# A change to a kernel

A Trainium2 kernel in Tile. Each change is traced through the code before it is run; then its result is given, and at the end why.

## The inputs

From the reference program:

~~~python
D_MODEL = 1024
BATCH = 1
SEQ = 512
DEPTH = 1
HG_WIDTH = D_MODEL // 2
HG_HEAD_DIM = 128
HG_HEADS = HG_WIDTH // HG_HEAD_DIM
ML_WIDTH = D_MODEL - HG_WIDTH
ML_V_DIM = 128
ML_HEADS = ML_WIDTH // ML_V_DIM
ML_QK_DIM = ML_V_DIM // 2
D_MIX = HG_WIDTH + ML_WIDTH
CONV_WIDTH = 4
D_FF = 2816
CHUNK = 64
EPS = 1e-6
SPLIT_SIZES = (HG_WIDTH, HG_WIDTH, HG_WIDTH, HG_WIDTH,
               ML_HEADS * ML_QK_DIM, ML_HEADS * ML_QK_DIM,
               ML_WIDTH, ML_WIDTH,
               ML_HEADS, ML_HEADS)
D_IN = 4 * HG_WIDTH + 2 * ML_HEADS * ML_QK_DIM + 2 * ML_WIDTH + 2 * ML_HEADS
kernel_name = "hymba_hgrn2_mlstm_macaron_sandwich"
_drawn_inputs = setup_inputs
def setup_inputs(seed: int = 0) -> dict:
    key = jax.random.key(seed)
    ks = jax.random.split(key, 16)
    nrm = jax.random.normal
    gate_bias = jnp.concatenate([
        0.1 * nrm(ks[8], (DEPTH, ML_HEADS)),
        jnp.linspace(3.0, 6.0, ML_HEADS)[None, :] + 0.1 * nrm(ks[9], (DEPTH, ML_HEADS))], axis=-1)
    return {
        "x": nrm(ks[0], (BATCH, SEQ, D_MODEL), jnp.float32),
        "norm_pre": 1.0 + 0.05 * nrm(ks[1], (DEPTH, 3, D_MODEL)),
        "norm_post": 1.0 + 0.05 * nrm(ks[2], (DEPTH, 3, D_MODEL)),
        "ffn1_w_in": nrm(ks[3], (DEPTH, D_MODEL, 2 * D_FF)) * D_MODEL ** -0.5,
        "ffn1_w_out": nrm(ks[4], (DEPTH, D_FF, D_MODEL)) * D_FF ** -0.5,
        "w_mix_in": nrm(ks[5], (DEPTH, D_MODEL, D_IN)) * D_MODEL ** -0.5,
        "conv_w": nrm(ks[6], (DEPTH, CONV_WIDTH, 2 * ML_HEADS * ML_QK_DIM)) * CONV_WIDTH ** -0.5,
        "conv_b": 0.02 * nrm(ks[7], (DEPTH, 2 * ML_HEADS * ML_QK_DIM)),
        "mlstm_gate_bias": gate_bias,
        "hgrn_lb_logits": 0.5 * nrm(ks[10], (DEPTH + 1, HG_WIDTH)),
        "hgrn_norm": 1.0 + 0.05 * nrm(ks[11], (DEPTH, HG_WIDTH)),
        "mlstm_norm": 1.0 + 0.05 * nrm(ks[12], (DEPTH, ML_WIDTH)),
        "w_mix_out": nrm(ks[13], (DEPTH, D_MIX, D_MODEL)) * D_MIX ** -0.5,
        "ffn2_w_in": nrm(ks[14], (DEPTH, D_MODEL, 2 * D_FF)) * D_MODEL ** -0.5,
        "ffn2_w_out": nrm(ks[15], (DEPTH, D_FF, D_MODEL)) * D_FF ** -0.5,
    }
def setup_inputs(seed=0):
    import zlib
    import numpy as np
    out = dict(_drawn_inputs(seed))
    spreads = {}
    factors = {'conv_b': 4.876}
    for name, (base, spread) in spreads.items():
        noise = np.random.default_rng([zlib.crc32(name.encode()), seed]).standard_normal(out[name].shape)
        drawn = base * np.exp(spread * noise) if base else spread * noise
        out[name] = __import__('jax').numpy.asarray(drawn.astype(out[name].dtype))
    for name, factor in factors.items():
        out[name] = (out[name] * factor).astype(out[name].dtype)
    return out
~~~

## The kernel

This version passes the check below. Parts that the changes do not touch are left out, as marked.

~~~python
from collections import deque
from contextlib import ExitStack, contextmanager
import concourse.bass as bass
import concourse.tile as tile
from concourse import mybir
from concourse.masks import make_identity
F32 = mybir.dt.float32
F32R = mybir.dt.float32r
AF = mybir.ActivationFunctionType
ALU = mybir.AluOpType
PSUM = bass.MemoryType.PSUM
P = 128
T = 512
D = 1024
FF = 2816
NT = T // P
ND = D // P
NF = FF // P
EPS = 1e-6
RAW, WBUF, PAD, LATE, NEAR = 3, 4, 128, 112, 48
PAIRS = NF // 2
HALF = T // 2
KH = ND // 2
FILL = (6, 5, 2, 2)
NH = 4
W = 512
HQ, HF, HI, HG, MQ, MV, MO, MG = 0, 512, 1024, 1536, 2048, 2560, 3072, 3584
LEVELS = (1, 64, 32, 16, 8, 4, 2)
TINY = 1e-37
I32 = mybir.dt.int32
HEAD = 3
HEADS = [("c1", 0), ("c3", 0), ("c2", 0), ("c4", 0), ("p1", 1), ("e1", 0), ("e3", 0)]
HEADS += [("e2", 0), ("p1", 2), ("p2", 1), ("e4", 0), ("p2", 2)]
ORDER = HEADS + [(p, 1) for p in ("p7", "p5", "p3", "p6")] + [("p5", 2), ("p7", 2), ("p3", 2), ("p4", 1), ("p6", 2)]
# ... lines 35 to 40 left out
    def __init__(self, key, src, a, b, ring="raw", depth=3, ahead=3, group=None):
        self.key, self.src, self.a, self.b, self.ring, self.depth, self.ahead = key, src, a, b, ring, depth, ahead
        self.group = group
class Item:
    def __init__(self, key, loads, rows=None, adds=(), dst=None):
        self.key, self.loads, self.rows, self.adds, self.dst = key, loads, rows, adds, dst
        self.reads = {key, *(k for pair in adds for k in pair)}
class Layer:
    def __init__(self, ctx, tc, aps):
# ... lines 50 to 52 left out
        pool = lambda name, **kw: ctx.enter_context(tc.tile_pool(name=name, bufs=1, **kw))
# ... lines 54 to 56 left out
        self.ident = self.cp.tile([P, P], F32, name="ident")
        make_identity(nc, self.ident)
        self.nhalf = self.cp.tile([P, 8], F32, name="nhalf")
        nc.gpsimd.memset(self.nhalf, -0.5)
        self.xs = self.cp.tile([P, NT, D], F32, name="xs")
        self.xq = [self.cp.tile([P, 2, KH, HALF], F32R, name=f"xq{n}") for n in range(4)]
        self.prm = self.cp.tile([P, 36], F32, name="prm")
    def nm(self, s):
        self.uid += 1
        return f"{s}_{self.uid}"
    def ps(self):
        return self.psp.tile([P, 512], F32, tag="ps", bufs=8, name=self.nm("ps"))
    def col(self, n=1):
        return self.sp.tile([P, n], F32, tag=f"col{n}", bufs={1: 12}.get(n, 4), name=self.nm("col"))
    def gain(self, tag, row):
        g = self.cp.tile([P, D], F32, tag=tag, bufs=1, name=self.nm(tag))
        self.nc.sync.dma_start(g, row.broadcast_to([P, D]))
        return g
    def gain_pe(self, tag, row):
        nc = self.nc
        g = self.cp.tile([P, D], F32, tag=tag, bufs=1, name=self.nm(tag))
        r = self.hf[0:1, 14:16, :].rearrange("p a t -> p (a t)")
        nc.sync.dma_start(r, row)
        one = self.st("one", P)[:1]
# ... lines 81 to 83 left out
        for h in range(2):
            ps = self.ps()
            v = slice(512 * h, 512 * h + 512)
            nc.tensor.matmul(ps, one, r[:, v], start=True, stop=True)
            nc.vector.tensor_copy(g[:, v], ps)
        return g
    def spin(self, n):
        for _ in range(n):
            self.nc.tensor.matmul(self.spare[:, :P], self.ident, self.ident, start=True, stop=True)
    def mm3(self, ps, sh, sl, mh, ml, start, stop, **kw):
        mm = self.nc.tensor.matmul
        mm(ps, sh, mh, start=start, stop=False, **kw)
        mm(ps, sh, ml, start=False, stop=False, **kw)
        mm(ps, sl, mh, start=False, stop=stop, **kw)
    def xop(self, k, part, t0, t1):
        q = self.xq[2 * (t0 // HALF) + k // KH]
        return q[:, part, k % KH, t0 % HALF : (t1 - 1) % HALF + 1]
    def weights(self, items):
# ... lines 102 to 113 left out
        for ld in order:
# ... lines 115 to 119 left out
            if ld.group is not None:
                latest[ld.group] = max(latest.get(ld.group, -1), at)
        for ld in order:
            self.due.setdefault(ats[ld] if ld.group is None else latest[ld.group], []).append(ld)
        self.first = {key: n[0] for key, n in users.items()}
        self.raw = {}
    def load_due(self, n):
        lds = self.due.pop(n, ())
        for ld in lds:
            pool = self.wp if ld.ring == "raw" else self.hpool
            self.raw[ld.key] = pool.tile([P, ld.a, ld.b], F32, tag=ld.ring, bufs=ld.depth, name=self.nm(ld.ring))
        for ld in sorted(lds, key=lambda ld: self.first[ld.key]):
            self.load(ld)
    def start_loads(self):
        lds = self.due[-1]
        self.due[-1] = []
        load, self.load = self.load, lambda ld: None
        self.due[-1] = lds
        self.load_due(-1)
        self.load = load
        return deque(sorted(lds, key=lambda ld: self.first[ld.key]))
    def load(self, ld):
        self.nc.sync.dma_start(self.raw[ld.key], ld.src)
    def split(self):
# ... lines 144 to 146 left out
        _, a, b = raw.shape
        if it.dst:
            w = it.dst()
        else:
            if self.wt is None:
                self.wt = self.wp.tile([P, 2 * D * WBUF + PAD], F32R, name="w")
            taken = {(n, late) for n, late, _ in self.slot.values()}
            fit = [(n, late) for late in (True, False) for n in self.free if (n - 1 if late else n + 1, not late) not in taken]
            n, late = next(f for f in fit if not f[1] or (it.key[0] == "mix" and b == 512))
            self.free.remove(n)
            o = PAD + 2 * D * n - 16 * late
# ... lines 158 to 181 left out
    def both(self, w):
        return w if isinstance(w, tuple) else (w[:, 0], w[:, 1])
    def place(self, t, a, late=False):
        o = LATE if late else 0
        return t[:, o : o + 2 * D].rearrange("p (b k t) -> p b k t", b=2, k=a)
    def feed(self, most=WBUF):
        while self.items and self.alive + sum(not own for _, own in self.ready) < most:
            for _ in self.split():
                pass
    def pull(self, feed=True):
        if feed:
            self.feed()
        w, own = self.ready.popleft()
        self.alive += not own
        return w
    def drop(self, w):
        self.alive -= 1
        self.free.append(self.slot.pop(id(w))[0])
    def rpow(self, ss, a, b):
        nc = self.nc
        n = ss.shape[1]
        m, r = self.col(n), self.col(n)
        nc.gpsimd.tensor_scalar(m, ss, a, b, op0=ALU.mult, op1=ALU.add)
        nc.gpsimd.tensor_tensor(r, m, self.nhalf[:, :n], op=ALU.pow)
        return r
    def turn(self, src, h):
        pt = self.ps()
        for c in range(4):
            k = 4 * h + c
            self.nc.tensor.transpose(pt[:, c * P : (c + 1) * P], src[:, k * P : (k + 1) * P], self.ident)
        return pt.rearrange("p (c t) -> p c t", c=4)
    def two(self, dst, i, src):
        v = slice((i % 2) * P, (i % 2 + 1) * P)
        self.nc.scalar.copy(dst[:, 0, :, v], src)
        self.nc.vector.tensor_tensor(dst[:, 1, :, v], src, dst[:, 0, :, v].bitcast(F32), op=ALU.subtract)
    def to_t(self, i, src, halves=(0, 1)):
        for h in halves:
            self.two(self.xq[2 * (i // 2) + h], i, self.turn(src, h))
    def part(self, i, h, src):
        pv = self.turn(src, h)
        v = slice(i * P, (i + 1) * P)
        dst = self.xq[h][:, :, :, v]
        yield
        self.nc.scalar.copy(dst[:, 0], pv)
        yield
        self.nc.vector.tensor_tensor(dst[:, 1], pv, dst[:, 0].bitcast(F32), op=ALU.subtract)
        yield
        self.nc.scalar.copy(self.xf[h][:, :, v], pv)
        yield
# ... lines 231 to 240 left out
        a21, two = self.left["e1"], self.left["e2"]
# ... lines 242 to 263 left out
    def to_s(self, i, src):
        if i < 2:
            for h in range(2):
                g = self.part(i, h, src)
                for _ in range(3):
                    next(g)
                self.copies.append(g)
        else:
            self.gs.append(self.sums(i, src))
            next(self.gs[-1])
    def junk(self):
        return self.sp.tile([P, 512], F32, tag="junk", bufs=1, name=self.nm("junk"))
    def rms(self, halves, scale=1.0):
        nc = self.nc
        s2 = 1.0 / (scale * scale)
# ... lines 279 to 288 left out
    def pre(self, i, g):
# ... lines 290 to 294 left out
        else:
            xn = self.sp.tile([P, D], F32, tag="xn", bufs=1, name=self.nm("xn"))
# ... lines 297 to 300 left out
        return xn
    def post0(self, ps, g, scale):
        y = self.st("y")
        parts = [ps]
        rms = self.rms(parts, scale)
        next(rms)
        self.nc.vector.tensor_tensor(y, ps, g[:, :512], op=ALU.mult)
        return y, parts, rms
    def post1(self, i, y, parts, rms, ps, g):
        nc = self.nc
        parts.append(ps)
        next(rms)
        nc.vector.tensor_tensor(ps, ps, g[:, 512:], op=ALU.mult)
        r = next(rms)
        for h, v in enumerate((y, ps)):
            x = self.xs[:, i, 512 * h : 512 * h + 512]
            added = nc.vector.scalar_tensor_tensor(x, v, r, x, op0=ALU.mult, op1=ALU.add)
        self.added = [self.square, added]
    @contextmanager
    def behind(self, *instructions):
        with ExitStack() as stack:
            for i in instructions:
                stack.enter_context(self.tc.issue_after(i.ins))
            yield
    def last(self, mm, ys, acc, g, after, trans, head):
        for i in range(NT):
            for left in mm(i):
                if i == NT - 1 and left == 2:
                    trans(i - 2)
            self.post1(i, *ys[i], acc[i], g)
            after(i)
            if i == 2:
                trans(0)
        head(trans)
    def in_mm(self, ps, w, t0, t1):
        hs = [(t, t + HALF) for t in range(t0, t1, HALF)]
        for k in range(ND):
            self.in_k(ps, w, k, hs)
    def in_k(self, ps, w, k, hs):
        mm = self.nc.tensor.matmul
        for n, (a, b) in enumerate(((0, 0), (0, 1), (1, 0))):
            for m, (u0, u1) in enumerate(hs):
                mm(
                    ps[:, u0:u1], w[:, a, k, :], self.xop(k, b, u0, u1),
                    start=k + n + m == 0, stop=k == ND - 1 and n == 2, skip_group_check=True,
                )
    def head_mm(self, w):
        ps = self.ps()
        for m, (a, b) in enumerate(((0, 0), (1, 0), (0, 1))):
            for k in range(ND):
                self.nc.tensor.matmul(
                    ps[:, :HALF], w[:, a, k, :], self.xop(k, b, 0, HALF), start=m + k == 0, stop=m == 2 and k == ND - 1
                )
        self.head.append((w, ps))
    def head4(self, trans):
        self.head = []
        for n in range(4):
            self.head_mm(self.pull())
            if n in (0, 2):
                trans(2 + n // 2)
    def open_ffn(self, ctx):
        hp = self.hpool = ctx.enter_context(self.tc.tile_pool(name=self.nm("hp"), bufs=1))
        self.hf = hp.tile([P, NF, T], F32, name=self.nm("hf"))
        self.xf = [self.hf[:, j : j + 2, :].rearrange("p a (b t) -> p (a b) t", t=HALF) for j in (NF - 4, NF - 2)]
        sq = [hp.tile([P, 2 * D + PAD], F32R, tag="s", bufs=3, name=self.nm("sq")) for _ in range(3)]
        self.sq = [self.place(t, KH, True) for t in sq]
        part = lambda o: sq[1][:, o : o + D].rearrange("p (k t) -> p k t", k=KH)
        self.sq = [self.both(self.sq[0]), (part(D + LATE), part(0)), self.both(self.sq[2])]
# ... lines 369 to 375 left out
        self.hs, self.bank, self.later, self.u, self.q, self.had = deque(), {}, deque(), {}, {}, set()
    def prod(self, p, t, feed=True):
        w, left = self.held.pop("c" + p[1]) if p[0] == "e" else self.pull(feed), self.left[p]
        if p[0] == "c":
            self.held[p] = w
        into = {"p2": "p1", "p4": "p5", "c2": "c1", "c4": "c3", "e2": "e1", "e4": "e3"}.get(p, p)
        ps = self.bank[into, t] = self.bank.get((into, t)) or self.ps()
# ... lines 383 to 395 left out
    def half(self, t, n):
        return self.hf[:, 2 * t : 2 * t + 2, HALF * n : HALF * (n + 1)]
    def two_by(self, ps):
        return ps.rearrange("p (a t) -> p a t", a=2)
    def after(self, p, t):
        had, bank, nc = self.had, self.bank, self.nc
# ... lines 402 to 429 left out
    def lag(self):
        while self.later:
            self.later.popleft()()
    def holes(self):
        for _ in range(4):
            self.ps()
    def ffn_head(self, trans):
# ... lines 437 to 448 left out
        S = lambda: [next(g) for g in self.gs]
# ... lines 450 to 481 left out
        def prod():
            p, t = head.popleft()
            self.prod(p, t, False)
            return lambda: self.after(p, t)
# ... lines 486 to 531 left out
    def full_split(self):
        for _ in self.split():
            pass
    def ffn_in(self):
        for p, t in ORDER[len(HEADS) :]:
            self.feed()
            self.lag()
            self.prod(p, t)
            self.after(p, t)
            if t == PAIRS - 1 and p in ("p7", "p6"):
                self.hs.append(self.h_tile(len(self.hs)))
        self.feed()
        self.lag()
    def h_tile(self, k2, dst=None):
        t = dst
        if t is None:
            t = self.place(self.hpool.tile([P, 2 * D + PAD], F32R, tag="s", bufs=3, name=self.nm("hs")), 2)
        src = self.hf[:, 2 * k2 : 2 * k2 + 2, :]
        self.nc.scalar.copy(t[:, 0], src)
        self.nc.vector.tensor_tensor(t[:, 1], src, t[:, 0].bitcast(F32), op=ALU.subtract)
        return t
    def ffn_out(self, gpost_row, scale, after, trans, head):
        NK2, LAST = PAIRS, 4
        seq = [k2 for _ in range(2) for k2 in range(NK2)]
        hs = self.hs
        made = [len(hs)]
        def more(n):
            while made[0] < min(n, len(seq)):
                k2 = seq[made[0]]
                last = made[0] == len(seq) - 1
                dst = self.xq[3].rearrange("p b k t -> p b (k t)").rearrange("p b (k t) -> p b k t", k=2) if last else None
                hs.append(self.h_tile(k2, dst))
                made[0] += 1
        def out_mm(ps, w, h, k2, i):
            for kk in range(2):
                k = 2 * k2 + kk
                s = slice(i * P, (i + 1) * P)
                self.mm3(ps, h[:, 0, kk, s], h[:, 1, kk, s], w[:, 0, kk, :], w[:, 1, kk, :], k == 0, k == NF - 1)
# ... lines 570 to 594 left out
        def mm(i):
            for m, (k2, w) in enumerate(ws):
                out_mm(acc[i], w, hs[m], k2, i)
                if i == NT - 1:
                    self.drop(w)
                yield LAST - 1 - m
        self.last(mm, ys, acc, g, after, trans, head)
    def fill(self, n):
        for _ in range(n):
            while self.jobs:
                try:
                    next(self.jobs[0])
                    break
                except StopIteration:
                    self.jobs.popleft()
    def until(self, name):
        while name not in self.got:
            self.fill(1)
    def job_f(self, name, then):
        w, ps = self.pull(), self.ps()
        for k in range(ND):
            self.in_k(ps, w, k, [(0, HALF), (HALF, T)])
            if k < ND - 1:
                yield
        self.drop(w)
        then(ps)
        self.got.add(name)
        yield
    def t_mm(self, ps, w, k, kk, i):
        s = (i * P, (i + 1) * P)
        self.mm3(ps, self.xop(k, 0, *s), self.xop(k, 1, *s), w[:, 0, kk, :], w[:, 1, kk, :], k == 0, k == ND - 1)
# ... lines 626 to 644 left out
        def item(src, a, b, rows=None):
            key = ("mix", len(made))
            made.append(Item(key, [Load(key, src, a, b)], rows))
        def f(c0):
            for n in range(4):
                item(w[:, c0 + n * P : c0 + (n + 1) * P].rearrange("(k p) f -> p k f", p=P), ND, P)
        pair = lambda m, k2, c0: m[k2 * 2 * P : (k2 + 1) * 2 * P, c0 : c0 + 512].rearrange("(k p) d -> p k d", p=P)
        def t(c0):
            for k2 in range(4):
                item(pair(w, k2, c0), 2, 512)
# ... lines 655 to 673 left out
        def load(t, r, group=None):
            ring = ("raw", 3) if t % 2 == 0 and r != "c" else ("raw2", 5)
            k, c = int(r in "cd"), int(r in "bd")
            c0 = c * FF + t * 2 * P
            src = w_in[k * 4 * P : (k + 1) * 4 * P, c0 : c0 + 2 * P].rearrange("(k p) f -> p k f", p=P)
            return Load((name, t, r), src, KH, 2 * P, *ring, 8, group)
# ... lines 680 to 695 left out
    def small_params(self):
        nc = self.nc
        mc = self.cp
        rows = self.sp.tile([36, P], F32, tag="junk", bufs=1, name="rows")
# ... lines 700 to 716 left out
        self.lb = mc.tile([P, 4], F32, name="lb")
        nc.vector.tensor_tensor(self.lb, e0, e1, op=ALU.mult)
        self.oml = mc.tile([P, 4], F32, name="oml")
        nc.vector.tensor_scalar(self.oml, self.lb, -1.0, 1.0, op0=ALU.mult, op1=ALU.add)
        self.gb = mc.tile([36, 1], F32, name="gb")
        nc.gpsimd.memset(self.gb, 0.0)
        bias = self.mlstm_gate_bias[0].rearrange("(g h) -> g h", g=2)
        for g in range(2):
            nc.sync.dma_start(self.gb[32 * g : 32 * g + 4, :], bias[g].rearrange("(h o) -> h o", o=1))
        self.tiny = mc.tile([P, 1], F32, name="tiny")
        nc.gpsimd.memset(self.tiny, TINY)
        self.one = mc.tile([P, 1], F32, name="one")
        nc.gpsimd.memset(self.one, 1.0)
    def masks(self, mc, mb):
        nc = self.nc
        self.ones = mb.tile([P, P], F32R, name="ones")
        nc.gpsimd.tensor_copy(self.ones, self.one.broadcast_to([P, P]))
        self.mask = mb.tile([P, len(LEVELS), 64], I32, name="mask")
        nc.gpsimd.memset(self.mask, 1)
# ... lines 736 to 741 left out
        self.eye = mb.tile([P, P], I32, name="eye")
# ... lines 743 to 746 left out
        sel = mb.tile([4, 6, 2, 64], F32, tag="tmp", bufs=1, name="sel")
        nc.gpsimd.memset(sel, 1.0)
        self.sel = mc.tile([36, 6, P], F32R, name="selr")
# ... lines 750 to 758 left out
    def forget_gates(self, mb):
# ... lines 760 to 762 left out
        for p in range(2):
            f = (self.sp, mb)[p].tile([P, 2, T], F32, tag=("xn", "tmp")[p], bufs=1, name=self.nm("f"))
# ... lines 765 to 772 left out
        for p, f in enumerate(fs):
            for a in range(2):
                h = 2 * p + a
                nc.vector.tensor_scalar(
                    f[:, a], f[:, a], self.oml[:, h : h + 1], self.lb[:, h : h + 1], op0=ALU.mult, op1=ALU.add
                )
            kk = mb.tile([P, 2, T], F32, tag="kk", bufs=2, name=self.nm("kk"))
            nc.vector.tensor_scalar(kk, f, -1.0, 1.0, op0=ALU.mult, op1=ALU.add)
            nc.scalar.activation(f, f, AF.Ln)
            self.kk.append(kk)
            self.fill(4)
        for p, f in enumerate(fs):
            G = mb.tile([P, 2, T], F32, tag="G", bufs=2, name=self.nm("G"))
            for a in range(2):
                for c in range(NT):
                    s = slice(c * P, (c + 1) * P)
                    nc.vector.tensor_tensor_scan(G[:, a, s], self.one.broadcast_to([P, P]), f[:, a, s], 0.0, op0=ALU.mult, op1=ALU.add)
            self.G.append(G)
            self.fill(4)
    def st(self, name, n=512, dt=F32):
        return self.sp.tile([P, n], dt, tag="st", bufs=4, name=self.nm(name))
    def hgrn_decays(self, p):
        nc = self.nc
        G, H = self.G[p], self.kk[p]
        nc.scalar.activation(H, H, AF.Ln, bias=self.tiny)
        nc.vector.tensor_tensor(H, G, H, op=ALU.subtract)
        chunks = lambda t: t.rearrange("p a (c t) -> p (a c) t", c=NT)
# ... lines 800 to 806 left out
        d = self.sp.tile([P, 2, T], F32, tag="xn", bufs=1, name=self.nm("ek"))
        nc.vector.tensor_tensor(chunks(d), end.broadcast_to([P, 8, P]), chunks(H), op=ALU.subtract)
        nc.scalar.activation(d, d, AF.Exp)
        return d
    def hgrn_edges(self, p, d):
        nc = self.nc
        qd = self.qd[:, 2 * p : 2 * p + 2, :]
        nc.vector.tensor_tensor(qd, self.q[p][:, :, P:], qd, op=ALU.mult)
        for a in range(2):
            pt = self.ps()
            for c in range(NT - 1):
                nc.tensor.transpose(pt[:, c * P : (c + 1) * P], d[:, a, c * P : (c + 1) * P], self.ident)
            nc.scalar.copy(self.kdt[:, 2 * p + a, :], pt[:, : 3 * P])
    def hgrn_lowest(self, p):
# ... lines 821 to 825 left out
        hi, lo = (by_a(self.cp.tile([P, D], F32R, tag=tag, bufs=1, name=self.nm(tag))) for tag in ("gpre", "gpost"))
        one = self.sp.tile([P, 2, T], F32, tag="xn", bufs=1, name=self.nm("one"))
        near, nhi, nlo = self.st("near"), self.st("nhi", dt=F32R), self.st("nlo", dt=F32R)
        nc.vector.tensor_tensor(one, q, kk, op=ALU.mult)
# ... lines 830 to 834 left out
        nc.vector.tensor_tensor(lo, one, hi.bitcast(F32), op=ALU.subtract)
# ... lines 836 to 838 left out
        for ops in ((hi[:, 0], lo[:, 0]), (hi[:, 1], lo[:, 1]), (nhi, nlo)):
            sc = self.ps()
            for n, m in enumerate(ops):
                nc.tensor.matmul(sc, self.ones, m, start=n == 0, stop=n == 1)
            scs.append(sc)
        yield
        for a in range(2):
            h = 2 * p + a
            nc.vector.copy_predicated(
                self.sT[:, 4 * h : 4 * h + 4, :], self.eye[:, None, :].broadcast_to([P, NT, P]),
                scs[a].rearrange("p (n s) -> p n s", s=P),
            )
        self.put(p, 0, scs[2])
        yield
    def put(self, p, n, sc):
        c = LEVELS[n]
        so = self.sT[:, 8 * p : 8 * p + 8, :].rearrange("p n (b two c) -> p n b two c", two=2, c=c)[:, :, :, 1, :]
        if c >= 32:
            sc3 = sc.rearrange("p (n b c) -> p n b c", n=8, c=c)
            for b in range(64 // c):
                r = slice(2 * c * b, 2 * c * b + c)
                self.nc.scalar.copy(so[r, :, b], sc3[r, :, b])
            return
        mk = self.mask[:, n : n + 1, :].broadcast_to([P, 8, 64]).rearrange("p n (b c) -> p n b c", c=c)
        self.nc.vector.copy_predicated(so, mk, sc.rearrange("p (n b c) -> p n b c", n=8, c=c))
    def hgrn_level(self, p, n, ke):
        nc = self.nc
# ... lines 866 to 872 left out
        el3 = el.rearrange("p (b c) -> p b c", c=c)
        ref = blk(G)[:, :, 0, c - 1 : c].broadcast_to([P, 512 // c, c])
        nc.vector.tensor_tensor(qe3, blk(G)[:, :, 1, :], ref, op=ALU.subtract)
        nc.vector.tensor_tensor(el3, ref, blk(kk)[:, :, 0, :], op=ALU.subtract)
        nc.scalar.activation(qe, qe, AF.Exp)
        nc.scalar.activation(blk(ke)[:, :, 0, :], el3, AF.Exp)
        yield
        nc.vector.tensor_tensor(qe3, qe3, blk(q)[:, :, 1, :], op=ALU.mult)
        yield
        sc = self.ps()
        k8, q8 = flat(ke).rearrange("p (n s) -> p n s", s=P), qe.rearrange("p (n u) -> p n u", u=64)
        for m in range(8):
            for b in range(1 if c < 32 else 64 // c):
                r = slice(2 * c * b, 2 * c * b + c) if c >= 32 else slice(0, P)
                u = slice(c * b, c * b + c) if c >= 32 else slice(0, 64)
                nc.tensor.matmul(
                    sc[r, 64 * m + u.start : 64 * m + u.stop], k8[:, m, r], q8[:, m, u], start=True, stop=True,
                    skip_group_check=True,
                )
        yield
        self.put(p, n, sc)
        yield
    def hgrn_levels(self, p, kes, per, then=lambda: None):
        L = [self.hgrn_lowest(p)] + [self.hgrn_level(p, n, kes[n % 2]) for n in range(1, len(LEVELS))]
        N = len(L)
        next(L[0])
        next(L[0])
# ... lines 900 to 918 left out
    def hgrn_states(self):
        nc = self.nc
        for c in range(NT - 1):
            ps = self.ps()
            for h in range(NH):
                nc.tensor.matmul(
                    ps[:, h * P : (h + 1) * P], self.kdt[:, h, c * P : (c + 1) * P], self.vh[:, c, h, :], start=True, stop=True
                )
            if c == 0:
                nc.vector.tensor_copy(self.S[:, :, 0, :], ps.rearrange("p (h v) -> p h v", h=NH))
            else:
                for h in range(NH):
                    nc.vector.scalar_tensor_tensor(
                        self.S[:, h, c, :], self.S[:, h, c - 1, :], self.eend[:, 4 * h + c : 4 * h + c + 1],
                        ps[:, h * P : (h + 1) * P], op0=ALU.mult, op1=ALU.add,
                    )
            self.fill(2)
    def gate_weights(self, mc, mb):
        nc = self.nc
        raw = mb.tile([P, ND, 8], F32, name="graw")
        nc.sync.dma_start(raw, self.w_mix_in[0][:, MG : MG + 8].rearrange("(k p) f -> p k f", p=P))
        self.gw = mb.tile([P, ND, 100], F32R, name="gw")
        nc.gpsimd.memset(self.gw.bitcast(I32), 0)
        for g in range(2):
            hi, lo = (self.gw[:, :, c0 + 32 * g : c0 + 32 * g + 4] for c0 in (0, 64))
            r = raw[:, :, 4 * g : 4 * g + 4]
            nc.gpsimd.tensor_copy(hi, r)
            nc.gpsimd.tensor_tensor(lo, r, hi.bitcast(F32), op=ALU.subtract)
    def job_rows(self):
        ps = self.ps()[:100]
        for k in range(ND):
            for n in range(2):
                for m in range(2):
                    v = slice(HALF * m, HALF * (m + 1))
                    self.nc.tensor.matmul(
                        ps[:, v], self.gw[:, k, :], self.xop(k, n, HALF * m, HALF * (m + 1)),
                        start=k + n + m == 0, stop=k == ND - 1 and n == 1, skip_group_check=True,
                    )
            if k % 2 == 1 and k < ND - 1:
                yield
        self.z = self.mb.tile([36, 2, T], F32, tag="tmp", bufs=1, name="z")
        self.nc.scalar.copy(self.z[:, 1], ps[64:100])
        self.nc.vector.scalar_tensor_tensor(self.z[:, 0], ps[0:36], self.gb, self.z[:, 1], op0=ALU.add, op1=ALU.add)
        self.got.add("rows")
        yield
    def gate_rows(self, mc):
# ... lines 965 to 967 left out
        t = self.sp.tile([P, T], F32, tag="junk", bufs=1, name="rowt")
        M, B = t[0:4], t[32:36]
        nc.vector.scalar_tensor_tensor(lf, x, -1.0, x, op0=ALU.mult, op1=ALU.min)
        nc.scalar.activation(lf, lf, AF.Exp)
        nc.scalar.activation(lf, lf, AF.Ln, bias=1.0)
        self.fill(3)
        nc.vector.scalar_tensor_tensor(lf, x, 0.0, lf, op0=ALU.min, op1=ALU.subtract)
        nc.vector.tensor_tensor_scan(B, self.one[32:36].broadcast_to([4, T]), lf, 0.0, op0=ALU.mult, op1=ALU.add)
        nc.vector.tensor_copy(b, B)
        nc.vector.tensor_tensor(i, i, b, op=ALU.subtract)
        nc.vector.tensor_tensor_scan(M, i, i, 0.0, op0=ALU.max, op1=ALU.max)
        self.fill(3)
        nm = mc.tile([36, T], F32R, name="nm2")
# ... lines 981 to 983 left out
        self.nm2 = nm
        nc.vector.tensor_tensor(b, b, M, op=ALU.add)
        nc.scalar.activation(b, b, AF.Exp, scale=-1.0)
        self.fill(1)
        def by_tokens():
            pt = self.ps()
            for c in range(NT):
                s = slice(c * P, (c + 1) * P)
                nc.tensor.transpose(pt[:, 4 * c : 4 * c + 4], i[:, s], self.ident[:4, :4])
                nc.tensor.transpose(pt[:, 16 + 4 * c : 20 + 4 * c], b[:, s], self.ident[:4, :4])
            self.aT = mc.tile([P, NT, NH], F32, name="aT")
            self.emT = mc.tile([P, NT, NH], F32, name="emT")
            nc.vector.tensor_copy(self.aT, pt[:, 0:16].rearrange("p (c h) -> p c h", c=NT))
            nc.vector.tensor_copy(self.emT, pt[:, 16:32].rearrange("p (c h) -> p c h", c=NT))
        return by_tokens
    def neg_m(self, n):
        ps = self.ps()
        mm = self.nc.tensor.matmul
        mm(ps, self.sel[:, n, :], self.nm2, start=True, stop=True)
        return ps
    def conv(self, n, ps):
        nc = self.nc
        x = self.st("cx")
        nc.scalar.copy(x, ps)
        tap = lambda j: self.prm[:, 4 * j + n : 4 * j + n + 1]
        y = self.qk[:, n, :]
        nc.vector.tensor_scalar(y, x, tap(3), self.prm[:, 16 + n : 17 + n], op0=ALU.mult, op1=ALU.add)
        for j in range(3):
            s = 3 - j
            nc.vector.scalar_tensor_tensor(y[:, s:], x[:, : T - s], tap(j), y[:, s:], op0=ALU.mult, op1=ALU.add)
    def mlstm_pair(self, p):
        nc = self.nc
        es = []
        for h in (2 * p, 2 * p + 1):
            nm = self.neg_m(h)
            nm4 = nm.rearrange("p (c t) -> p c t", c=NT)
            e = self.st("e")
            e4 = e.rearrange("p (c t) -> p c t", c=NT)
            nc.vector.tensor_tensor(e4, nm4, self.aT[:, :, h : h + 1].broadcast_to([P, NT, P]), op=ALU.add)
            nc.vector.tensor_copy(self.nend[:, h, :].rearrange("p (c o) -> p c o", o=1), nm4[:, :, P - 1 : P])
            nc.vector.tensor_scalar(e, e, 0.0, None, op0=ALU.min)
# ... lines 1025 to 1031 left out
        for c in range(NT):
            s = slice(c * P, (c + 1) * P)
            for a in range(2):
                o = slice(64 * a, 64 * a + 64)
                nc.tensor.matmul(scs[a][:, s], self.qk[o, 2 + p, s], self.qk[o, p, s], start=True, stop=True)
        yield
        for a in range(2):
            nc.vector.scalar_tensor_tensor(self.pT[:, 2 * p + a, :], scs[a], 0.125, es[a], op0=ALU.mult, op1=ALU.mult)
        yield
    def mlstm_scores(self, mc):
        nc = self.nc
        self.nend = mc.tile([P, NH, NT], F32, name="nend")
        self.pT = mc.tile([P, NH, T], F32, name="pT")
        H = [self.mlstm_pair(p) for p in range(2)]
# ... lines 1046 to 1056 left out
        w = mc.tile([P, NT, NH], F32, name="w")
        nc.vector.tensor_tensor(w, self.aT, self.nend.rearrange("p h c -> p c h"), op=ALU.add)
        nc.scalar.activation(w, w, AF.Exp)
        self.qdm = mc.tile([P, 2, 3 * P], F32, name="qdm")
        self.kw = mc.tile([P, 2, 3, P], F32, name="kw")
        self.C = mc.tile([P, 2, 3, 258], F32, name="C")
        nc.gpsimd.memset(self.C, 0.0)
        dcs = []
        for p in range(2):
# ... lines 1066 to 1070 left out
            nc.vector.tensor_tensor(
                d.rearrange("p (c t) -> p c t", c=3), n4[:, 1:, :], n4[:, :3, P - 1 : P].broadcast_to([P, 3, P]), op=ALU.subtract
            )
            nc.scalar.activation(d, d, AF.Exp)
# ... lines 1075 to 1083 left out
            for c in range(3):
                nc.tensor.transpose(pt[:, c * P : (c + 1) * P], self.qk[:, 2 + p, c * P : (c + 1) * P], self.ident)
            nc.vector.tensor_tensor(
                self.kw[:, p].rearrange("p c (a d) -> p (c a) d", a=2),
                pt[:, : 3 * P].rearrange("p (n d) -> p n d", d=64),
                wp[:, :, None].broadcast_to([P, 6, 64]),
                op=ALU.mult,
            )
            nc.vector.scalar_tensor_tensor(self.qdm[:, p, :], self.qk[:, p, P:], 0.125, d, op0=ALU.mult, op1=ALU.mult)
            self.fill(3)
        for c in range(3):
            for p in range(2):
                ps = self.ps()
                nc.tensor.matmul(
                    ps[:, :258], self.kw[:, p, c, :], self.vm[:, c, 2 * p : 2 * p + 2, :].rearrange("p a v -> p (a v)"),
                    start=True, stop=True,
                )
                for a in range(2):
                    r = slice(64 * a, 64 * a + 64)
                    v = slice(129 * a, 129 * a + 129)
                    if c == 0:
                        nc.vector.tensor_copy(self.C[r, p, 0, v], ps[r, v])
                    else:
                        nc.vector.scalar_tensor_tensor(
                            self.C[r, p, c, v], self.C[r, p, c - 1, v], dcs[p][r, c - 1 : c], ps[r, v], op0=ALU.mult, op1=ALU.add
                        )
            self.fill(2)
    def hgrn_values(self, c):
        nc = self.nc
        ph = self.ps()
        for h in range(NH):
            o = ph[:, h * P : (h + 1) * P]
            nc.tensor.matmul(o, self.sT[:, 4 * h + c, :], self.vh[:, c, h, :], start=True, stop=c == 0)
            if c:
                nc.tensor.matmul(o, self.qd[:, h, (c - 1) * P : c * P], self.S[:, h, c - 1, :], start=False, stop=True)
        sq = self.sp.tile([P, 512], F32, tag="junk", bufs=1, name=self.nm("sq"))
        nc.scalar.activation(sq, ph, AF.Square)
        yield
        ss = self.col(4)
        nc.vector.tensor_reduce(ss, sq.rearrange("p (h v) -> p h v", h=4), axis=mybir.AxisListType.X, op=ALU.add)
        f = self.rpow(ss, 1.0 / P, EPS)
        yield
        y = self.y[:, c, :W]
        for h in range(NH):
            v = slice(h * P, (h + 1) * P)
            nc.vector.scalar_tensor_tensor(y[:, v], ph[:, v], f[:, h : h + 1], y[:, v], op0=ALU.mult, op1=ALU.mult)
        yield
    def mlstm_values(self, c):
        nc = self.nc
        s = slice(c * P, (c + 1) * P)
        pm = []
        for p in range(2):
            ps = self.ps()
            if c:
                nc.tensor.matmul(ps[:, :258], self.qdm[:, p, (c - 1) * P : c * P], self.C[:, p, c - 1, :], start=True, stop=False)
            for a in range(2):
                o = ps[:, 129 * a : 129 * a + 129]
                nc.tensor.matmul(o, self.pT[:, 2 * p + a, s], self.vm[:, c, 2 * p + a, :], start=c == 0, stop=c == 0 or a == 1)
            pm.append(ps[:, :258].rearrange("p (a v) -> p a v", a=2))
        sq = self.sp.tile([P, 512], F32, tag="junk", bufs=1, name=self.nm("sq"))
        den, ab, ss, r = self.col(4), self.col(4), self.col(4), self.col(4)
        for p in range(2):
            nc.scalar.activation(sq[:, 256 * p : 256 * p + 256].rearrange("p (a v) -> p a v", a=2), pm[p][:, :, :P], AF.Square)
        yield
        for p in range(2):
            nc.vector.tensor_copy(den[:, 2 * p : 2 * p + 2].rearrange("p (a o) -> p a o", o=1), pm[p][:, :, P : P + 1])
        nc.vector.tensor_reduce(ss, sq.rearrange("p (h v) -> p h v", h=4), axis=mybir.AxisListType.X, op=ALU.add)
        nc.vector.scalar_tensor_tensor(ab, den, -1.0, den, op0=ALU.mult, op1=ALU.max)
        nc.vector.tensor_tensor(ab, ab, self.emT[:, c, :], op=ALU.max)
        nc.vector.reciprocal(r, ab)
        nc.vector.tensor_tensor(ss, ss, r, op=ALU.mult)
        nc.vector.tensor_tensor(ss, ss, r, op=ALU.mult)
        f = self.rpow(ss, 1.0 / P, EPS)
        nc.gpsimd.tensor_tensor(f, f, r, op=ALU.mult)
        yield
        for p in range(2):
            nc.vector.tensor_tensor(
                self.y[:, c, W + 256 * p : W + 256 * p + 256].rearrange("p (a v) -> p a v", a=2),
                pm[p][:, :, :P],
                f[:, 2 * p : 2 * p + 2].rearrange("p (a o) -> p a o", o=1).broadcast_to([P, 2, P]),
                op=ALU.mult,
            )
        yield
    def chunks(self, make, n):
        G = [make(c) for c in range(NT)]
        for s in range(NT + 2):
            for back in (2, 1, 0):
                if 0 <= s - back < NT:
                    next(G[s - back])
            self.fill(n)
    def mixer(self):
        nc, tc = self.nc, self.tc
        self.got, self.jobs = set(), deque()
        with tc.tile_pool(name="ma", bufs=1) as ma:
            self.vh = ma.tile([P, NT, NH, P], F32, name="vh")
            self.vm = ma.tile([P, NT, NH, 129], F32, name="vm")
            self.qk = ma.tile([P, NT, T], F32, name="qk")
            self.sT = ma.tile([P, 16, P], F32, name="sT")
            self.qd = ma.tile([P, NH, 3 * P], F32, name="qd")
            self.kdt = ma.tile([P, NH, 3 * P], F32, name="kdt")
            self.S = self.kdt.rearrange("p h (c v) -> p h c v", v=P)
            self.eend = ma.tile([P, 16], F32, name="eend")
            with tc.tile_pool(name="mb", bufs=1) as mb:
                self.mb = mb
                kes = [mb.tile([P, 2, T], F32, name=f"ke{n}") for n in range(2)]
                self.q = [mb.tile([P, 2, T], F32, tag="q", bufs=2, name=f"q{p}") for p in range(2)]
# ... lines 1190 to 1196 left out
                self.jobs.append(
                    self.job_t("mv", lambda i, ps: nc.scalar.copy(self.vm[:, i, :, :P], ps.rearrange("p (h v) -> p h v", h=NH)))
                )
                with tc.issue_after(self.pow.ins):
# ... lines 1201 to 1204 left out
                with tc.issue_after(self.pow.ins):
                    nc.gpsimd.memset(self.sT, 0.0)
                    self.masks(ma, mb)
                    nc.gpsimd.memset(self.vm[:, :, :, P : P + 1], 1.0)
                self.until("hq3")
                for n in range(NH):
                    nc.scalar.activation(self.q[n // 2][:, n % 2], qps[n], AF.Silu)
                self.hgrn_levels(0, kes, FILL[0])
                self.until("rows")
                nc.scalar.activation(self.qk, self.qk, AF.Silu)
                self.hgrn_levels(1, kes, FILL[1], self.gate_rows(ma))
            with tc.tile_pool(name="mc", bufs=1) as mc:
                self.y = mc.tile([P, NT, D], F32, name="y")
# ... lines 1218 to 1221 left out
                self.jobs.append(self.job_t("mo", self.gate_mo))
                self.chunks(self.mlstm_values, FILL[2])
                self.until("hg")
                self.chunks(self.hgrn_values, FILL[3])
                self.until("mo")
                for i in range(NT):
                    self.to_t(i, self.y[:, i], (0,))
                self.mix_out0()
    def gate_mo(self, i, ps):
        nc = self.nc
        g = self.st("mo")
        nc.scalar.activation(g, ps, AF.Sigmoid)
        y = self.y[:, i, W:]
        nc.vector.tensor_tensor(y, y, g, op=ALU.mult)
# ... lines 1236 to 1251 left out
    def mix_out1(self, *then):
        acc = [self.ps() for _ in range(NT)]
        ws = [self.pull() for _ in range(4)]
        def mm4(i):
            for k2, w in enumerate(ws):
                for kk in range(2):
                    self.t_mm(acc[i], w, 2 * k2 + kk, kk, i)
                if i == NT - 1:
                    self.drop(w)
                yield 3 - k2
        self.last(mm4, self.ys, acc, self.g, *then)
def layer(tc, aps):
    with ExitStack() as ctx:
        L = Layer(ctx, tc, aps)
# ... lines 1266 to 1273 left out
        def norm(i, row=None):
            if i == 0 and row is not None:
                gp[0] = L.gain("gpre", pre[row : row + 1, :])
            xn[i] = L.pre(i, gp[0])
        def trans(i):
            L.to_t(i, xn[i])
        def trans_s(i):
            L.to_s(i, xn[i])
        def store(i):
            for h in range(2):
                v = slice(512 * h, 512 * h + 512)
                nc.sync.dma_start(out[0, i * P : (i + 1) * P, v], L.xs[:, i, v])
        with ExitStack() as f1:
            L.open_ffn(f1)
            with tc.manual_schedule():
                first = L.start_loads()
                gp[0] = L.gain_pe("gpre", pre[0:1, :])
                for i in range(NT):
                    for h in range(2):
                        v = slice(512 * h, 512 * h + 512)
                        (nc.scalar if i < 2 and h else nc.sync).dma_start(L.xs[:, i, v], x[0, i * P : (i + 1) * P, v])
                    if i:
# ... lines 1296 to 1310 left out
_INS = [
# ... lines 1312 to 1314 left out
_OUTS = [((1, 512, 1024), "float32")]
def kernel(**inputs):
# ... lines 1317 to 1323 left out
    for name in _INS:
        a = _np.ascontiguousarray(inputs[name])
        arrays[f"in_{name}_dram"] = a
        args.append(nc.dram_tensor(f"in_{name}_dram", a.shape, _mybir.dt.from_np(a.dtype), kind="ExternalInput").ap())
    for i, (shape, dtype) in enumerate(_OUTS):
        dt = _mybir.dt.from_np(_np.dtype(dtype))
        args.append(nc.dram_tensor(f"out_{i}_dram", shape, dt, kind="ExternalOutput").ap())
# ... lines 1331 to 1335 left out
~~~

## The check

Each version is built for the chip and then run in the instruction-level simulator with its race detector on. The run must end, and the outputs must be finite and agree with the reference within bounds. A version can fail by a data race, a semaphore race, a deadlock, NaN or inf, wrong values, a read of memory that it has not written, or a refusal by the build. The simulator fills memory that was never written with NaN and refuses most reads of bytes that still belong to an earlier tile. Tile gives a tile its slot at its first write; tiles of one tag take their slots in the order in which the code first writes them, while other ready work may be reordered; a deadlock over slots is found when the kernel is built. The race detector takes semaphore waits and drains, with what follows from them, as order. Queue order serves between TensorE's matmuls and transposes, except in the row-tile case below; on another engine it does not order a compute instruction's write after an earlier compute instruction's read, whatever the distance. It also counts as data races, when nothing orders them, two engines on one PSUM bank and 32-partition quadrant, reads included; two matmuls from different row tiles of one tiling mode into one bank and quadrant; and two Pool instructions in which different Q7 cores both read or both write the same 16 partitions, the cores being counted from each operand's start partition. A wait on an engine's compute instruction covers its earlier compute instructions. Most reads of SBUF or PSUM bytes last written under another tensor's name are refused, padding included.

## Change 1, to the kernel above

~~~diff
--- before.py
+++ after.py
@@ -21,7 +21,7 @@
 PAIRS = NF // 2
 HALF = T // 2
 KH = ND // 2
-FILL = (6, 5, 2, 2)
+FILL = (7, 5, 2, 2)
 NH = 4
 W = 512
 HQ, HF, HI, HG, MQ, MV, MO, MG = 0, 512, 1024, 1536, 2048, 2560, 3072, 3584
@@ -853,7 +853,7 @@
     def put(self, p, n, sc):
         c = LEVELS[n]
         so = self.sT[:, 8 * p : 8 * p + 8, :].rearrange("p n (b two c) -> p n b two c", two=2, c=c)[:, :, :, 1, :]
-        if c >= 32:
+        if c >= 16:
             sc3 = sc.rearrange("p (n b c) -> p n b c", n=8, c=c)
             for b in range(64 // c):
                 r = slice(2 * c * b, 2 * c * b + c)
@@ -881,13 +881,14 @@
         yield
         sc = self.ps()
         k8, q8 = flat(ke).rearrange("p (n s) -> p n s", s=P), qe.rearrange("p (n u) -> p n u", u=64)
+        r, u = {64: (32, 64), 32: (32, 32), 16: (16, 16)}.get(c, (32, 64))
+        blocks = [(0, 0), (32, 0)] if c == 64 else [(2 * c * b, b) for b in range(64 // c)] if c >= 16 else [(32 * b, 0) for b in range(4)]
         for m in range(8):
-            for b in range(1 if c < 32 else 64 // c):
-                r = slice(2 * c * b, 2 * c * b + c) if c >= 32 else slice(0, P)
-                u = slice(c * b, c * b + c) if c >= 32 else slice(0, 64)
+            for s0, b in blocks:
+                v = slice(64 * m + u * b, 64 * m + u * b + u)
                 nc.tensor.matmul(
-                    sc[r, 64 * m + u.start : 64 * m + u.stop], k8[:, m, r], q8[:, m, u], start=True, stop=True,
-                    skip_group_check=True,
+                    sc[s0 : s0 + r, v], k8[:, m, s0 : s0 + r], q8[:, m, u * b : u * b + u],
+                    start=True, stop=True, skip_group_check=True,
                 )
         yield
         self.put(p, n, sc)
@@ -1007,7 +1008,7 @@
         nc.scalar.copy(x, ps)
         tap = lambda j: self.prm[:, 4 * j + n : 4 * j + n + 1]
         y = self.qk[:, n, :]
-        nc.vector.tensor_scalar(y, x, tap(3), self.prm[:, 16 + n : 17 + n], op0=ALU.mult, op1=ALU.add)
+        nc.scalar.activation(y, ps, AF.Identity, scale=tap(3), bias=self.prm[:, 16 + n : 17 + n])
         for j in range(3):
             s = 3 - j
             nc.vector.scalar_tensor_tensor(y[:, s:], x[:, : T - s], tap(j), y[:, s:], op0=ALU.mult, op1=ALU.add)
@@ -1094,10 +1095,11 @@
         for c in range(3):
             for p in range(2):
                 ps = self.ps()
-                nc.tensor.matmul(
-                    ps[:, :258], self.kw[:, p, c, :], self.vm[:, c, 2 * p : 2 * p + 2, :].rearrange("p a v -> p (a v)"),
-                    start=True, stop=True,
-                )
+                for a in range(2):
+                    r, v = slice(64 * a, 64 * a + 64), slice(129 * a, 129 * a + 129)
+                    nc.tensor.matmul(
+                        ps[r, v], self.kw[:, p, c, r], self.vm[:, c, 2 * p + a, :], start=True, stop=True, skip_group_check=True
+                    )
                 for a in range(2):
                     r = slice(64 * a, 64 * a + 64)
                     v = slice(129 * a, 129 * a + 129)
@@ -1131,15 +1133,21 @@
     def mlstm_values(self, c):
         nc = self.nc
         s = slice(c * P, (c + 1) * P)
-        pm = []
+        banks = [self.ps() for _ in range(2)]
+        if c:
+            for p, a in ((0, 0), (1, 1), (1, 0), (0, 1)):
+                r, v = slice(64 * a, 64 * a + 64), slice(129 * a, 129 * a + 129)
+                nc.tensor.matmul(
+                    banks[p][:, v], self.qdm[r, p, (c - 1) * P : c * P], self.C[r, p, c - 1, v],
+                    start=True, stop=False, skip_group_check=True,
+                )
         for p in range(2):
-            ps = self.ps()
-            if c:
-                nc.tensor.matmul(ps[:, :258], self.qdm[:, p, (c - 1) * P : c * P], self.C[:, p, c - 1, :], start=True, stop=False)
             for a in range(2):
-                o = ps[:, 129 * a : 129 * a + 129]
-                nc.tensor.matmul(o, self.pT[:, 2 * p + a, s], self.vm[:, c, 2 * p + a, :], start=c == 0, stop=c == 0 or a == 1)
-            pm.append(ps[:, :258].rearrange("p (a v) -> p a v", a=2))
+                o = banks[p][:, 129 * a : 129 * a + 129]
+                nc.tensor.matmul(
+                    o, self.pT[:, 2 * p + a, s], self.vm[:, c, 2 * p + a, :], start=c == 0, stop=True, skip_group_check=True
+                )
+        pm = [ps[:, :258].rearrange("p (a v) -> p a v", a=2) for ps in banks]
         sq = self.sp.tile([P, 512], F32, tag="junk", bufs=1, name=self.nm("sq"))
         den, ab, ss, r = self.col(4), self.col(4), self.col(4), self.col(4)
         for p in range(2):
~~~

### Trace

1. Hunks in order.
 - `FILL = (7, 5, 2, 2)`: at most one more job step per fill in `self.hgrn_levels(0, kes, FILL[0])`.
 - `put`: the ScalarE branch now also takes c = 16; it reads bank `sc` and writes `sT`.
 - `hgrn_level`: the matmuls into `sc` are cut into `blocks` with new `r`, `u`, `s0`; same `ps` bank, same `ke` and `qe`.
 - `conv`: the first tap moves from VectorE on `x` to ScalarE on `ps`, writing `self.qk[:, n, :]`.
 - `mlstm_scores`: the state matmul becomes two matmuls, 64 output rows by 129 columns each.
 - `mlstm_values`: `banks` replaces per-`p` `ps`; for c > 0 four matmuls of K = 64 replace two of K = 128; start and stop flags change.

2. `FILL`. `fill(n)` advances the first job at most n times and drops a job on `StopIteration`; when `self.jobs` is empty it does nothing. `until` advances whatever is still missing. An extra step moves job code earlier among the level code. The body of `hgrn_levels` and `job_t` are partly left out, so the exact interleaving of `ps` first writes cannot be laid out. The printed part of `fill` bounds the change to order only.

3. `hgrn_level`, loops by hand. LEVELS index 1 is c = 64: r = 32, u = 64, blocks (0,0), (32,0). For m = 0, `sc[0:32, 0:64]` takes `k8[:, 0, 0:32]` and `q8[:, 0, 0:64]`; the second block takes rows 32:64. Together that is rows 0:64, what `put` reads with `slice(0, 64)`.
 c = 32: blocks (0,0), (64,1). For m = 3, b = 1: rows 64:96, columns 224:256, `q8[:, 3, 32:64]`. `put` reads `sc3[64:96, :, 1]`, which at n = 3 is columns 192+32 to 192+64. They agree.
 c = 16: r = u = 16, blocks (0,0), (32,1), (64,2), (96,3). For m = 7, b = 3: rows 96:112, columns 448+48 = 496 to 512.
 c = 8, 4, 2: `.get` gives (32, 64), blocks (0,0), (32,0), (64,0), (96,0): all 128 rows by 64 columns for each m, so the whole bank is written before `copy_predicated` reads all of `sc`.

4. Could these matmuls collide or clear one another? All have K = 128, since the partition index is `:` in both operands, so there is one row tile. Output starts are 0, 32, 64, 96. Each has start and stop True with nothing to accumulate; a later `first_mm` clears bits, not data. Nothing is lost.

5. `put` at c = 16: `so` is [P, 8, 4, 16], and `so[32b:32b+16, :, b]` has shape [16, 8, 16], equal to `sc3[r, :, b]`. The old mask for this level selected the first c rows of each 2c block with their own column block, if it encodes the level structure; its fill lines are partly left out. The printed c = 32 copy has the same geometry, and the read PSUM elements are exactly those of step 3. ScalarE may read PSUM and write SBUF; the copies start at partitions 0, 32, 64, 96. Tile tracks `sT` between ScalarE and VectorE.

6. `conv`: does the new ScalarE instruction read legal operands? `scale=tap(3)` and `bias=self.prm[:, 16+n:17+n]` are [P, 1] SBUF pointers, and the Trainium skill states that ACTIVATE takes both as per-partition pointers and computes func(scale·in + bias). `ps` is complete, since `then(ps)` runs after the last `in_k`. The result is tap3·ps + bias, as before. The three following VectorE instructions read `x` and `y`, both written by ScalarE, with Tile's waits for the tracked tiles. Closed by `y = self.qk[:, n, :]` being the only destination.

7. State matmul. For a = 0, `ps[0:64, 0:129]` takes `kw[:, p, c, 0:64]`; for a = 1, `ps[64:128, 129:258]` takes `kw[:, p, c, 64:128]`. K = 128 both times, so there is one row tile. The quadrants are disjoint, so each start clears only its own bits. The readers touch only `ps[r, v]`, those same two blocks. The off-diagonal blocks of `C` remain zero from `nc.gpsimd.memset(self.C, 0.0)`. Fine.

8. `mlstm_values`, c = 0: the `if c` block is skipped. Four K = 128 matmuls run with start=True, stop=True; each is a complete sum, and the second clear in a bank takes only bits. Correct.

9. `mlstm_values`, c = 1, the four new matmuls with M = 128 and N = 129:
 - (0,0): rows 0:64 of `qdm` and `C`, into bank A columns 0:129, all four quadrants.
 - (1,1): rows 64:128, into bank B columns 129:258.
 - (1,0): rows 0:64, into bank B columns 0:129.
 - (0,1): rows 64:128, into bank A columns 129:258.
 K = 64 starting at 0 or at 64 gives two row tiles of one 64-row tiling mode. (1,1) and (1,0) stand next to each other, on different row tiles, both writing bank B over partitions 0 to 127.

10. Does anything order that pair? `banks[1]` is one PSUM tile, and between the two instructions no other engine acts and no wait is written. Tile gives two TensorE instructions on one PSUM tile queue order only, and queue order does not serve across row tiles of one tiling mode in one bank and quadrant. Disjoint columns do not help: the Trainium skill's PSUM page says that two TensorE writes from different row tiles of one tiling mode into one bank and quadrant raise the collision. The waits on `qdm` and `C` come from VectorE and concern earlier producers, so they put no edge from completion of (1,1) to start of (1,0). The interleaved order separates banks for (0,0) with (1,1), and for (1,0) with (0,1), but not for the middle pair. Bank A has the same conflict between (0,0) and (0,1), with two instructions between them. By contrast `mlstm_pair` puts its 64-row products in separate banks: `scs[a][:, s]`. The old line contracted all 128 rows of `self.C[:, p, c - 1, :]`, hence one row tile. This is a PSUM data race, repeated for c = 2 and 3.

11. Flags of the same block. (0,1) has start=True over all partitions of bank A, so it clears the whole 2 KiB bank's bits, including columns 0:129 that (0,0) had set. Then `o = banks[0][:, 0:129]` with `start=c == 0`, False, finds clear bits and overwrites: the inter-chunk term of head 0 is lost. In bank B, (1,0) clears columns 129:258, so head 3 loses its term. `in_k` shows the contrasting form, `start=k + n + m == 0`, one start per bank. This would give finite wrong values for tokens from 128 on, seen only when outputs are compared.

12. Weighing. The FILL, level, conv and state hunks trace clean on the printed lines. Two faults lie in `mlstm_values` for c > 0: the unordered row tiles of step 10, present in the instruction stream on any schedule because no edge exists, and the lost partial sums of step 11. The race is met while the instructions run, before the final comparison can show the wrong numbers. The forecast is a failure by a PSUM data race between (1,1) and (1,0) in `banks[1]`.

Verdict before the run: it fails with a data race (chance of passing: 3 in 100).

### Result

The version failed with a data race.

~~~text
PsumBankConflict: PSUM bank conflict (core 0): PE WRITE(ps_468_5412) and the earlier PE WRITE(ps_468_5412) both use PSUM bank 1, partitions 0-31, and nothing orders them: the earlier instruction is PE instruction #3780 and engine PE is only synchronized with PE instructions through #3758. PSUM collision: two Tensor Engine matmuls from different row tiles (stationary operands at SBUF partitions 64 and 0, tiling mode 64x128) write the same PSUM bank quadrant (partitions 0-127 and 0-127) without ordering. The PE array runs different row tiles of one tiling mode concurrently; on trn2 this is NRT error 1004 (PSUM_COLLISION) at 4 or more fp32 columns per matmul and silently wrong sums at 1-2 columns.
Prior Instruction I-5414 :  PE Matmult wait:S[Activation_49]>=334 out=[dt.float32@ps_468_5412_set+129:[[512, 128], [1, 129]]] in=[dt.float32@C_5267_set+99975:[[1548, 64], [1, 129]], dt.float32@qdm_5265_set+49536:[[768, 64], [1, 128]]] start_tensor_calc=True stop_tensor_calc=False tile_size=(64, 128) tile_position=(64, 0) 
Current Instruction I-5415 :  PE Matmult out=[dt.float32@ps_468_5412_set:[[512, 128], [1, 129]]] in=[dt.float32@C_5267_set+774:[[1548, 64], [1, 129]], dt.float32@qdm_5265_set+384:[[768, 64], [1, 128]]] start_tensor_calc=True stop_tensor_calc=False tile_size=(64, 128) tile_position=(0, 0) 
~~~

## Trying a fix

Steps 10 and 11 found this: I-5414 is (1,1), row tile 64, and I-5415 is (1,0), row tile 0, both in `banks[1]`. A bank per `a` supplies one row tile each without extra slots; `start=p == a` leaves one clear per bank.

~~~diff
--- before.py
+++ after.py
@@ -1139,21 +1139,21 @@
                 r, v = slice(64 * a, 64 * a + 64), slice(129 * a, 129 * a + 129)
                 nc.tensor.matmul(
-                    banks[p][:, v], self.qdm[r, p, (c - 1) * P : c * P], self.C[r, p, c - 1, v],
-                    start=True, stop=False, skip_group_check=True,
+                    banks[a][:, 129 * p : 129 * p + 129], self.qdm[r, p, (c - 1) * P : c * P], self.C[r, p, c - 1, v],
+                    start=p == a, stop=False, skip_group_check=True,
                 )
         for p in range(2):
             for a in range(2):
-                o = banks[p][:, 129 * a : 129 * a + 129]
+                o = banks[a][:, 129 * p : 129 * p + 129]
                 nc.tensor.matmul(
                     o, self.pT[:, 2 * p + a, s], self.vm[:, c, 2 * p + a, :], start=c == 0, stop=True, skip_group_check=True
                 )
-        pm = [ps[:, :258].rearrange("p (a v) -> p a v", a=2) for ps in banks]
+        pm = [ps[:, :258].rearrange("p (h v) -> p h v", h=2) for ps in banks]
         sq = self.sp.tile([P, 512], F32, tag="junk", bufs=1, name=self.nm("sq"))
         den, ab, ss, r = self.col(4), self.col(4), self.col(4), self.col(4)
-        for p in range(2):
-            nc.scalar.activation(sq[:, 256 * p : 256 * p + 256].rearrange("p (a v) -> p a v", a=2), pm[p][:, :, :P], AF.Square)
-        yield
-        for p in range(2):
-            nc.vector.tensor_copy(den[:, 2 * p : 2 * p + 2].rearrange("p (a o) -> p a o", o=1), pm[p][:, :, P : P + 1])
+        for a in range(2):
+            nc.scalar.activation(sq.rearrange("p (h a v) -> p h a v", h=2, a=2)[:, :, a, :], pm[a][:, :, :P], AF.Square)
+        yield
+        for a in range(2):
+            nc.vector.tensor_copy(den.rearrange("p (h a o) -> p h a o", a=2, o=1)[:, :, a, :], pm[a][:, :, P : P + 1])
         nc.vector.tensor_reduce(ss, sq.rearrange("p (h v) -> p h v", h=4), axis=mybir.AxisListType.X, op=ALU.add)
         nc.vector.scalar_tensor_tensor(ab, den, -1.0, den, op0=ALU.mult, op1=ALU.max)
@@ -1165,9 +1165,9 @@
         nc.gpsimd.tensor_tensor(f, f, r, op=ALU.mult)
         yield
-        for p in range(2):
+        for a in range(2):
             nc.vector.tensor_tensor(
-                self.y[:, c, W + 256 * p : W + 256 * p + 256].rearrange("p (a v) -> p a v", a=2),
-                pm[p][:, :, :P],
-                f[:, 2 * p : 2 * p + 2].rearrange("p (a o) -> p a o", o=1).broadcast_to([P, 2, P]),
+                self.y[:, c, W:].rearrange("p (h a v) -> p h a v", h=2, a=2)[:, :, a, :],
+                pm[a][:, :, :P],
+                f.rearrange("p (h a o) -> p h a o", a=2, o=1)[:, :, a, :].broadcast_to([P, 2, P]),
                 op=ALU.mult,
             )
~~~

Bank 0 now receives only row tile 0 and bank 1 only row tile 64, so the unordered pair is gone. Each bank is cleared once, before its second head, and the products with `pT` then accumulate onto both heads. The bank count stays at two. The new risk is the head order in the strided views: all three readers map bank `a`, position `p` to head 2p + a, as `emT` expects. Left-out lines carry a small remaining risk. Chance of passing: 88 in 100.

The patched version passed the check.

The pass confirms that the ordering fault and the lost sums are gone together; the patch, not run on a chip, cures both. It gives up no part of the change. Two phrases need limits: "only row tile 0" and "only row tile 64" hold among the 64-row products, since the `pT` products contract 128 rows in both banks, and "cleared once" holds for c > 0, because `start=c == 0` clears each bank twice at c = 0. No run tested a hunk alone.

## Why change 1 failed

The deciding rule is in the message and the Trainium skill's PSUM page: queue order does not separate different row tiles of one tiling mode in one bank and quadrant. The previous kernel was protected by contracting all 128 rows in one matmul per bank, `self.C[:, p, c - 1, :]`. A chip would be harmed: the PSUM page measured error 1004 from 4 fp32 columns per matmul, and here there are 129.

The trace in hindsight. The forecast was right. Steps 9 and 10 decided it and named the very pair, (1,1) then (1,0), in `banks[1]`. The numbers of steps 3, 7, 9 and 11 recount correctly.

The failing run stopped at that pair, so the `banks[0]` pair and the repeats at c = 2 and 3 were not reached in the failing form.

Step 11's second fault was not run by itself, but follows from the flags: the second `start=True` in a bank clears the first columns' bits, and the later `start=False` overwrites heads 0 and 3. The patched version lacks it: `start=p == a` is true for (0,0) and (1,1), the first product issued into each bank, and false for the second.

Steps 2 and 5 leaned on left-out lines (job order, mask), without bearing on the verdict. The patched version passed with those hunks in place.

To carry over. When a matmul's contraction is cut so that several row tiles are in use, list for each PSUM bank and quadrant the row tiles of one tiling mode whose matmuls write there. Different ones need separate banks or quadrants, or a real order between them, while matmuls of one row tile may share the bank in queue order. Also count the `start=True` flags per bank and quadrant when partial sums are still open there.
